# A change to a kernel

A Trainium2 kernel in raw Bass. Each change is traced through the code before it is run; then its result is given, and at the end why.

## The inputs

From the reference program:

~~~python
D_MODEL = 1024
BATCH = 1
SEQ = 256
DEPTH = 1
HEAD_DIM = 128
N_HEADS_MOBA = 8
N_HEADS_GDN = 8
MOBA_WIDTH = N_HEADS_MOBA * HEAD_DIM
GDN_WIDTH = N_HEADS_GDN * HEAD_DIM
MOBA_BLOCK = 256
MOBA_TOPK = 3
MOBA_Q_CHUNK = 32
GDN_CHUNK = 64
CONV_WIDTH = 4
ROPE_THETA = 10000.0
D_FF = -(-8 * D_MODEL // (3 * 256)) * 256
PLE_DIM = 256
EPS = 1e-6
IN_SIZES = (MOBA_WIDTH, MOBA_WIDTH, MOBA_WIDTH, 3 * GDN_WIDTH, GDN_WIDTH,
            N_HEADS_GDN, N_HEADS_GDN, D_MODEL, D_MODEL)
IN_SPLITS = tuple(int(s) for s in np.cumsum(IN_SIZES)[:-1])
IN_WIDTH = int(sum(IN_SIZES))
DEPTH_2 = 2
GRID_W = 64
CTX_LEN = 256
N_MOD = 6
SSD_HEADS = 16
SSD_HEAD_DIM = 64
SSD_INNER = SSD_HEADS * SSD_HEAD_DIM
SSD_GROUPS = 4
SSD_STATE = 128
SSD_CONV = 5
SSD_CHUNK = 128
SSD_BC = SSD_GROUPS * SSD_STATE
SSD_CONV_DIM = SSD_INNER + 2 * SSD_BC
SSD_STATE_COLS = SSD_CONV_DIM + 2 * SSD_HEADS
CF_CH = 1024
CF_KERNEL = 31
AB_IN = SSD_INNER + SSD_STATE_COLS + 2 * CF_CH
HG_HEADS = 8
def setup_inputs(seed=0):
    out = dict(first_inputs(seed))
    for name, value in second_inputs(seed + 1).items():
        if name != "x":
            out[name + "_2"] = value
    return out
def setup_inputs(seed=0):
    import zlib
    import numpy as np
    out = dict(_drawn_inputs(seed))
    spreads = {}
    factors = {'ctx_2': 4.794,
     'c_ctx_2': 3.672,
     'ssd_conv_b_2': 8.0,
     'ssd_d_2': 7.697,
     'ssd_norm_g_2': 3.192,
     'cf_dw_b_2': 8.0,
     'cf_ln_g_2': 4.587,
     'cf_ln_b_2': 27.106,
     'hg_lb_2': 21.544,
     'hg_norm_g_2': 3.378}
    for name, (base, spread) in spreads.items():
        noise = np.random.default_rng([zlib.crc32(name.encode()), seed]).standard_normal(out[name].shape)
        drawn = base * np.exp(spread * noise) if base else spread * noise
        out[name] = jnp.asarray(drawn.astype(out[name].dtype))
    for name, factor in factors.items():
        out[name] = (out[name] * factor).astype(out[name].dtype)
    return out
~~~

## The kernel

This version passes the check below. Parts that the changes do not touch are left out, as marked.

~~~python
from contextlib import ExitStack, contextmanager
from dataclasses import dataclass
import numpy as np
import concourse.bass as bass
from concourse import mybir
F32 = mybir.dt.float32
I32 = mybir.dt.int32
ALU = mybir.AluOpType
ACT = mybir.ActivationFunctionType
AX = mybir.AxisListType
P = 128
D = 1024
# ... lines 13 to 23 left out
EXPERTS = 16
CHOICES = 2
CAP = 64
ITEMS = 32
OVER = 2 * CAP
# ... lines 29 to 34 stand in the diff
    i = np.arange(P)
    f = np.float32
    tri = (i[:, None] <= i[None, :])
    c = {}
    c["ident"] = np.eye(P, dtype=f)
# ... lines 40 to 67 left out
    c["slots"] = np.tile(np.arange(P, dtype=f) % CAP, (P, 1))
# ... lines 69 to 72 left out
    c["before"] = np.tile((k[None, :] < k[:, None]).astype(f).reshape(1, 16), (P, 1))
# ... lines 74 to 108 left out
PIECES, COLS, VTILES = vector_plan()
# ... lines 110 to 152 left out
        self.at = 0
# ... lines 154 to 212 left out
class Kit:
    def __init__(self, nc, hold):
# ... lines 215 to 224 left out
        self.token_rows = nc.dram_tensor("token_rows", (MOST_ROWS, D), F32, kind="Internal").ap()
# ... lines 226 to 235 left out
    def c(self, name, rows=P):
        at, n = CONST_AT[name]
        if name in FIRST_BLOCK_ONLY:
            return self.const_first[0:rows, at - KEPT_WORDS:at - KEPT_WORDS + n]
        return self.const[0:rows, at:at + n]
    def col(self, name, k=0):
        at = COLS[name][k]
        return self.vec[:, at:at + 1]
    def cols(self, name, k, n):
        at = COLS[name][k]
        assert COLS[name][k + n - 1] == at + n - 1
        return self.vec[:, at:at + n]
def turn(kit, groups):
    nc = kit.nc
    with stage(nc, "turned", "copied_v", "copied_a") as (block, turned, copied_v, copied_a):
        @block.tensor
        def _(pe):
            for n, (sources, _) in enumerate(groups):
# ... lines 254 to 256 left out
                for src in sources:
                    rows, width = src.shape
                    last = pe.transpose(kit.bank[n % 4][0:width, at:at + rows], src, kit.c("ident")[0:rows, 0:rows])
                    at += rows
                last.then_inc(turned, 1)
        @block.vector
        def _(dve):
            for n, (sources, dst) in list(enumerate(groups))[0::2]:
                dve.wait_ge(turned, n + 1)
                total = sum(s.shape[0] for s in sources)
# ... lines 267 to 271 left out
        def _(act):
            for n, (sources, dst) in list(enumerate(groups))[1::2]:
                act.wait_ge(turned, n + 1)
                total = sum(s.shape[0] for s in sources)
# ... lines 276 to 279 left out
class NormTail:
# ... lines 281 to 312 left out
    def wait(self, pe, c):
        n = len(self.parts)
        if c in self.by_vector:
            pe.wait_ge(self.by_v, n * sum(1 for b in self.by_vector if b <= c))
        else:
            pe.wait_ge(self.by_a, n * sum(1 for b in range(c + 1) if b not in self.by_vector))
def rmsnorm(kit, x, parts, tiles=DC, width=D, loads=None, prepare=None, root_bank=1, tail=False, whole=None, by_vector_last=(3, 7)):
    nc = kit.nc
    T = x.shape[2]
    FOURTH = T // 4
# ... lines 323 to 325 left out
    with ExitStack() as mem:
# ... lines 327 to 331 left out
        with stage(nc, "squared_a", "squared_v", "summed", "mean_ready", "root_ready", "inverted", "spread", "scaled", "v") as (
# ... lines 333 to 355 left out
            def _(pe):
                for c in order:
                    if c in by_vector:
                        pe.wait_ge(squared_v, sum(1 for b in by_vector if b <= c))
                    else:
                        pe.wait_ge(squared_a, sum(1 for b in range(c + 1) if b not in by_vector))
# ... lines 362 to 653 left out
def moba(kit, qkv, v_tok, y):
    nc = kit.nc
    scale = HD ** -0.5
    with ExitStack() as mem:
# ... lines 658 to 660 left out
        with stage(nc, "scored", "maxed", "exped", "normed", "pt_ready", "pt_copied", "y_ready", "y_copied", "v") as (
                block, scored, maxed, exped, normed, pt_ready, pt_copied, y_ready, y_copied, vsem):
# ... lines 663 to 665 left out
            def _(pe):
# ... lines 667 to 680 left out
                def output(h):
                    o = kit.bank[4 + h % 2]
                    pe.wait_ge(pt_copied, h + 1)
                    if h >= 2:
                        pe.wait_ge(y_copied, h - 1)
# ... lines 686 to 731 left out
            def _(act):
# ... lines 733 to 739 left out
                def copy_output(h):
                    act.wait_ge(y_ready, h + 1)
                    act.copy(y[:, h, :], kit.bank[4 + h % 2][:, 0:SEQ]).then_inc(y_copied, 1)
# ... lines 743 to 830 left out
def attention_beside_project(kit, qkv, vt, y, projection, finish):
# ... lines 832 to 836 left out
    with ExitStack() as mem:
# ... lines 838 to 844 left out
        with stage(nc, "tiles_ready", "evacuated", "swapped", "swap_read", "rotated", "v_turned", "v_copied", "scored", "maxed", "exped",
                   "normed", "pt_ready", "pt_copied", "y_ready", "y_copied", "v") as (
                block, ready, evacuated, swapped, swap_read, rotated, v_turned, v_copied, scored, maxed, exped, normed, pt_ready,
                pt_copied, y_ready, y_copied, vsem):
# ... lines 849 to 855 left out
            def _(pe):
# ... lines 857 to 883 left out
                def output(h):
                    o = kit.bank[4 + h % 2]
                    pe.wait_ge(pt_copied, h + 1)
                    if h >= 2:
                        pe.wait_ge(y_copied, h - 1)
# ... lines 889 to 958 left out
            def _(act):
# ... lines 960 to 964 left out
                def copy_output(h):
                    act.wait_ge(y_ready, h + 1)
                    act.copy(y[:, h, :], kit.bank[4 + h % 2][:, 0:SEQ]).then_inc(y_copied, 1)
# ... lines 968 to 977 left out
    at = (b % 4) * P
# ... lines 979 to 1068 left out
        at, attn = new("a_t", 2), new("attn_t", 2)
# ... lines 1070 to 1261 left out
def gated_hidden(kit, x, T, widths, hidden, zero, norm, ple):
# ... lines 1263 to 1270 left out
    FOURTH = T // 4
    with ExitStack() as mem:
# ... lines 1273 to 1275 left out
        with stage(nc, "pair_ready", "silu_ready", "hidden_ready", "zeroed", "p_loaded", "p_turned", "p_copied", "ple_ready", "ple_copied", "ple_squared",
# ... lines 1277 to 1346 left out
            def _(act):
                act.dma_start(ple.tokens, ple.source.rearrange("(t p) d -> p t d", p=P)).then_inc(p_loaded, 16)
                for n in range(done[-1]):
                    act.wait_ge(pair_ready, n + 1)
                    if n >= 2:
                        act.wait_ge(hidden_ready, n - 1)
# ... lines 1353 to 1361 left out
            def _(dve):
                norm.vector(dve)
                for n in range(done[-1]):
                    dve.wait_ge(silu_ready, n + 1)
                    dve.tensor_tensor(hidden[:, n, :], sg[:, n % 2, :], kit.bank[2 + n % 2][:, 0:T], ALU.mult).then_inc(hidden_ready, 1)
# ... lines 1367 to 1416 left out
def start(kit, inp, const, rows, x, x_out):
    with stage(kit.nc, "rows_zeroed", "const_loaded", "x_loaded", "gain_loaded") as (block, rows_zeroed, const_loaded, x_loaded, gain_loaded):
# ... lines 1419 to 1429 left out
        def _(dve):
            dve.memset(rows[:, :, :], 0.0).then_inc(rows_zeroed, 1)
        @block.scalar
        def _(act):
            act.wait_ge(rows_zeroed, 1)
            act.dma_start(rows[row:row + count, tile, :], rows_of(name, inp[name])[first:first + count]).then_inc(gain_loaded, 16)
# ... lines 1436 to 1438 left out
def start_rest(kit, inp, const, rows, ctx, small):
# ... lines 1440 to 1444 left out
    def scalar(act):
        for name, first, count, tile, row in PIECES[1:]:
            act.dma_start(rows[row:row + count, tile, :], rows_of(name, inp[name])[first:first + count]).then_inc(kit.rest_loaded, 16)
# ... lines 1448 to 1529 left out
CTX, LAT = slice(0, SEQ), slice(SEQ, T2)
# ... lines 1531 to 1537 left out
def expert_unit(inp, layer, e, j):
    w = inp[("moe_w_gate_2", "moe_w_up_2")[j % 2] if j < 4 else "moe_w_down_2"][layer]
    w = w[e] if isinstance(e, int) else w[bass.ds(e, 1)].rearrange("e k n -> (e k) n")
    rows, at = (4 * P, 4 * P * (j // 2)) if j < 4 else (2 * P, 2 * P * (j - 4))
# ... lines 1542 to 1544 left out
def plan_second(feed, inp):
    kpn = lambda w: w.rearrange("(k p) n -> p k n", p=P)
    wide = lambda w, base=0: (lambda i, j: w[:, :, base + WIDE * j:base + WIDE * (j + 1)])
    ab = kpn(inp["ab_w_in_2"][0])
# ... lines 1549 to 1593 left out
        at = AB_XBC + WIDE * i if i < 8 else AB_Z + WIDE * (i - 8)
# ... lines 1595 to 1825 left out
def ssd(kit, inp, hn, xbc, z, out, spare):
    nc = kit.nc
    NT = T2 // P
    with ExitStack() as mem:
        y = hn.rearrange("p c t -> p (c t)").rearrange("p (t d) -> p t d", t=NT)
        with ExitStack() as m2:
# ... lines 1832 to 1896 left out
            with ExitStack() as m3:
# ... lines 1898 to 1900 left out
                with stage(nc, "cb_ready", "cb_copied", "rows_ready", "args_ready", "exp_ready", "m_ready", "xdt_ready",
# ... lines 1902 to 1905 left out
                    def _(pe):
# ... lines 1907 to 1923 left out
                        for q, (t, g) in enumerate(steps):
# ... lines 1925 to 1928 left out
                            if q >= 2:
                                pe.wait_ge(y_copied, q - 1)
# ... lines 1931 to 1965 left out
                    def _(act):
# ... lines 1967 to 1975 left out
                        for q, (t, g) in enumerate(steps):
# ... lines 1977 to 1979 left out
                            act.copy(y[:, t, g * 256:(g + 1) * 256], kit.bank[6 + q % 2][:, 0:256]).then_inc(y_copied, 1)
# ... lines 1981 to 2049 left out
def even_output(kit, y, xbc, z, so, cf, residual, loads):
    nc = kit.nc
    feed = kit.feed
    FOURTH = T2 // 4
    tiles, HALF = 2 * DC, DC // 2
    with ExitStack() as mem:
        sq = mem.enter_context(kit.sb("squares", [P, DC, T2]))
        rstd = mem.enter_context(kit.sb("rstd", [P, FOURTH]))
        with stage(nc, "turned", "skipped", "gated", "squared", "summed", "mean_ready", "root_ready", "inverted", "spread", "scaled", "ready", "evacuated", "v") as (
# ... lines 2059 to 2067 left out
            def _(pe):
                def turns(first):
                    for c in range(first, first + HALF):
                        if c >= HALF:
                            pe.wait_ge(skipped, c - HALF + 1)
# ... lines 2073 to 2147 left out
def route(kit, inp, hn, T, share, tokens, places_of, over_rows, norm):
    nc = kit.nc
    NT = T // P
    with ExitStack() as mem:
# ... lines 2152 to 2170 left out
            v.by(dve.tensor_tensor(ge[:, 0:G], ge[:, 0:G], table("before"), ALU.mult))
# ... lines 2172 to 2229 left out
        with stage(nc, "counted", "v") as (block, counted, vsem):
            before = kit.bank[0][:, 0:NT * 16].rearrange("p (t n) -> p t n", t=NT)
            total = kit.bank[1][:, 0:16]
            fulls = -(-(T - CAP) // over_rows)
# ... lines 2234 to 2242 left out
            def _(dve):
# ... lines 2244 to 2246 left out
                v.by(dve.tensor_scalar(full[:, 0:fulls], kit.c("count")[:, 0:fulls], float(over_rows), CAP + 0.5, ALU.mult, ALU.add))
                v.by(dve.tensor_scalar(first_of[:, :], number, float(CAP), None, ALU.mult))
                v.link(dve, dve.tensor_scalar(delta[:, :], number, -float(CAP), float((EXPERTS - 1) * CAP), ALU.mult, ALU.add))
# ... lines 2250 to 2259 left out
                v.link(dve, dve.scalar_tensor_tensor(over[:, :, :], places[:, :, :], CAP - 0.5, by_token(delta[:, :]), ALU.is_gt, ALU.mult))
# ... lines 2261 to 2278 left out
def experts(kit, T, table, share, tokens, add, inp, layer, places_of, ahead, spare):
# ... lines 2280 to 2282 left out
    HALF, FOURTH = D // 2, DC // 2
    UNITS, RING = EXPERTS * SLOTS, SLOTS + AHEAD
    assert UNITS % RING == 0
    weights, places, start, upto, _, _, _ = share
    most = EXPERTS + max(1, (CHOICES * T - 1) // CAP)
    assert most <= ITEMS
    lane = lambda ab: slice(ab * CAP, (ab + 1) * CAP)
    with ExitStack() as mem:
        new = lambda name, *shape: mem.enter_context(kit.sb(name, [P, *shape]))
        rows = kit.token_rows
        pick = spare[:, 3, 0:NT * CAP].rearrange("p (t n) -> p t n", t=NT)
        weigh, spread = spare[:, 4, 0:T].rearrange("p (t n) -> p t n", t=NT), spare[:, 5, 0:T]
        xt, xg = spare[:, 6, :], new("gathered", FOURTH, 2, CAP)
        sg, hidden, ht, y = new("silu_gate", 256), new("expert_hidden", 256), new("hidden_turned", 2, 2, CAP), new("expert_out", HALF)
# ... lines 2297 to 2299 left out
        which, skipped = new("item_expert", 16), new("skipped_tokens", 16)
        gate_bank, up_bank, x_bank, h_bank, y_bank, w_bank = kit.bank[0:6]
        with stage(nc, "units_used", "rows_written", "row_loaded", "pick_ready", "weigh_ready", "gathered", "xt_copied", "x_turned", "x_copied", "silu_ready",
                   "hidden_ready", "h_turned", "h_copied", "y_copied", "spread_turned", "spread_copied", "scattered", "added", "table_ready", "v",
                   *[f"unit_loaded{j}" for j in range(SLOTS)]) as (
                block, used, rows_written, row_loaded, pick_ready, weigh_ready, gathered, xt_copied, x_turned, x_copied, silu_ready, hidden_ready, h_turned,
                h_copied, y_copied, spread_turned, spread_copied, scattered, added, table_ready, vsem, *unit_loaded):
            def last_over(engine):
                engine.wait_ge(table_ready, 1)
                return engine.value_load(table[0:1, ITEMS:ITEMS + 1], min_val=1, max_val=most - EXPERTS - 1)
            slot = [(feed.taken + j) % SLOTS for j in range(SLOTS)]
            ahead_before = [n - 1 for n in kit.ahead_loads]
            def load_rows(eng, at):
                for ab in range(2):
                    src = rows[at * CAP:(at + 1) * CAP, ab * HALF:(ab + 1) * HALF] if isinstance(at, int) else \
                        rows[bass.ds(at * CAP, CAP), ab * HALF:(ab + 1) * HALF]
                    eng.dma_start(xt[lane(ab), :], src).then_inc(row_loaded, 16)
# ... lines 2317 to 2333 left out
            def _(pool):
                pool.wait_ge(kit.rows_zeroed, 16 * (MOST_ROWS // P))
                for which_row in range(2):
                    for t in range(NT):
                        pool.indirect_dma_start(rows[:, :], bass.IndirectOffsetOnAxis(ap=places_of[:, which_row, t:t + 1], axis=0),
                                                tokens[:, t, :], None).then_inc(rows_written, 16)
            @block.sync
            def _(sp):
# ... lines 2342 to 2348 left out
                e = sp.value_load(table[0:1, EXPERTS:EXPERTS + 1], min_val=0, max_val=EXPERTS - 1)
# ... lines 2350 to 2352 left out
                with sp.Fori(0, last) as i:
                    e = sp.value_load(table[0:1, bass.ds(i + (EXPERTS + 1), 1)], min_val=0, max_val=EXPERTS - 1)
# ... lines 2355 to 2359 left out
            def _(pe):
                by_products = lambda at: isinstance(at, int) and at < BY_PRODUCTS
                def gather(at):
                    pe.wait_ge(pick_ready, at + 1)
                    for t in range(NT):
                        for ab in range(2):
                            last = pe.matmul(x_bank[lane(ab), :], pick[:, t, :], tokens[:, t, ab * HALF:(ab + 1) * HALF],
                                             start=t == 0, stop=t == NT - 1)
                    last.then_inc(gathered, 1)
                def turn_gathered(at, over=None):
                    if by_products(at):
                        pe.wait_ge(xt_copied, at + 1)
                    elif isinstance(at, int):
                        pe.wait_ge(row_loaded, (at - BY_PRODUCTS) * 32 + 32)
                    else:
                        pe.wait_ge(row_loaded, over * 32 + (EXPERTS + 2 - BY_PRODUCTS) * 32)
                    for c in range(FOURTH):
                        last = pe.transpose(x_bank[:, c * P:(c + 1) * P], xt[:, c:HALF:FOURTH], kit.c("ident"))
# ... lines 2378 to 2383 left out
                def gate_up(at, j, over):
                    unit = arrived(pe, at, j, over).rearrange("p (k n) -> p k n", k=4)
                    bank = (gate_bank, up_bank)[j % 2]
                    for k in range(4):
                        for ab in range(2):
                            last = pe.matmul(bank[lane(ab), 0:256], xg[:, k, j // 2, :], unit[:, k, ab * 256:(ab + 1) * 256],
                                             start=j < 2 and k == 0, stop=j >= 2 and k == 3)
                    last.then_inc(used, 1)
                def scatter(item, m):
                    if m == 0:
                        pe.wait_ge(spread_copied, item + 1)
                        pe.wait_ge(y_copied, item + 1)
                    if not isinstance(item, int) or item + m > 0:
                        pe.wait_ge(added, item * 4 + m)
                    for ab in range(2):
                        last = pe.matmul(kit.bank[6 + ab][:, 0:T], y[lane(ab), m * P:(m + 1) * P], spread[lane(ab), :], start=True, stop=True)
                    last.then_inc(scattered, 1)
                def turn_hidden(at):
                    pe.wait_ge(hidden_ready, at + 1)
                    for b in range(2):
                        last = pe.transpose(h_bank[:, b * P:(b + 1) * P], hidden[:, b:256:2], kit.c("ident"))
                    last.then_inc(h_turned, 1)
                def down(at, j, over):
                    if j == 0:
                        pe.wait_ge(h_copied, at + 1)
                    unit = arrived(pe, at, 4 + j, over).rearrange("p (k n) -> p k n", k=2)
                    for b in range(2):
                        for ab in range(2):
                            last = pe.matmul(y_bank[lane(ab), :], ht[:, b, j, :], unit[:, b, ab * HALF:(ab + 1) * HALF],
                                             start=j == 0 and b == 0, stop=j == 1 and b == 1)
                    last.then_inc(used, 1)
                def item(at, former, over=None):
# ... lines 2416 to 2420 left out
                    if isinstance(at, int) and by_products(at + 1):
# ... lines 2422 to 2429 left out
                for at in range(EXPERTS):
                    item(at, at - 1 if at else None)
                last = last_over(pe)
                with pe.Fori(0, last + 1) as i:
                    item(i + EXPERTS, i + (EXPERTS - 1), i)
                pe.wait_ge(row_loaded, last * 32 + 32 * (EXPERTS + 3 - BY_PRODUCTS))
                for m in range(4):
                    scatter(last + EXPERTS, m)
            @block.scalar
            def _(act):
                by_products = lambda at: isinstance(at, int) and at < BY_PRODUCTS
                def copy_gathered(at):
                    act.wait_ge(gathered, at + 1)
                    act.copy(xt[:, :], x_bank[:, :]).then_inc(xt_copied, 1)
                def copy_turned(at):
                    act.wait_ge(x_turned, at + 1)
                    act.copy(xg[:, :, :, :].rearrange("p c a s -> p (c a s)"), x_bank[:, :]).then_inc(x_copied, 1)
                    if not by_products(at + 1):
                        if isinstance(at, int) and at + 1 == BY_PRODUCTS:
                            act.wait_ge(rows_written, 16 * 2 * NT)
                        load_rows(act, at + 1)
                def item(at):
                    act.wait_ge(used, at * SLOTS + 3)
                    act.activation(sg[:, :], gate_bank[:, 0:256], ACT.Silu).then_inc(silu_ready, 1)
                    if isinstance(at, int) and by_products(at + 1):
                        copy_gathered(at + 1)
                    act.wait_ge(h_turned, at + 1)
                    act.copy(ht[:, :, :, :].rearrange("p b a s -> p (b a s)"), h_bank[:, 0:256]).then_inc(h_copied, 1)
# ... lines 2458 to 2461 left out
                    act.copy(y[:, :], y_bank[:, :]).then_inc(y_copied, 1)
                copy_gathered(0)
                copy_turned(0)
                for at in range(EXPERTS):
                    item(at)
                last = last_over(act)
                with act.Fori(0, last + 1) as i:
                    item(i + EXPERTS)
            @block.vector
            def _(dve):
                v = Signal(vsem)
                place_of = lambda t, at: places[:, t, at:at + 1] if isinstance(at, int) else lists[:, t, 1, bass.ds(at, 1)]
                weight_of = lambda t, at: weights[:, t, at:at + 1] if isinstance(at, int) else lists[:, t, 0, bass.ds(at, 1)]
                def choose(at):
                    for t in range(NT):
                        ins = dve.tensor_scalar(pick[:, t, :], kit.c("count")[:, 0:CAP], place_of(t, at), None, ALU.is_equal)
                    ins.then_inc(pick_ready, 1)
# ... lines 2479 to 2486 left out
                def overflow_table():
# ... lines 2488 to 2497 left out
                    v.by(dve.tensor_copy(table[:, EXPERTS:ITEMS], which[:, :]))
                    v.by(dve.tensor_scalar(table[:, ITEMS:ITEMS + 1], upto[:, 15:16], 2.0, 1.0, ALU.max, ALU.subtract))
                    v.link(dve, dve.tensor_tensor(skipped[:, :], number, skipped[:, :], ALU.subtract))
                    v.link(dve, dve.tensor_scalar(skipped[:, :], skipped[:, :], float(CAP), float(CAP), ALU.mult, ALU.add))
                    for w, of_expert in enumerate((weights, places)):
# ... lines 2503 to 2505 left out
                        v.link(dve, dve.tensor_reduce(lists[:, :, w, EXPERTS:ITEMS], part[:, :], AX.X, ALU.add))
                    v.link(dve, dve.tensor_tensor(lists[:, :, 1, EXPERTS:ITEMS], lists[:, :, 1, EXPERTS:ITEMS],
                                                  skipped[:, :].unsqueeze(1).broadcast_to([P, NT, 16]), ALU.subtract))
                    dve.nop().then_inc(table_ready, 1)
                def item(at, former):
                    if isinstance(at, int) and at + 1 < BY_PRODUCTS:
                        dve.wait_ge(gathered, at + 1)
# ... lines 2513 to 2521 left out
                    dve.tensor_tensor(hidden[:, :], sg[:, :], up_bank[:, 0:256], ALU.mult).then_inc(hidden_ready, 1)
# ... lines 2523 to 2525 left out
                for at in range(EXPERTS):
# ... lines 2527 to 2530 left out
                with dve.Fori(0, last + 1) as i:
                    item(i + EXPERTS, i + (EXPERTS - 1))
                for m in range(4):
                    add_scattered(last + EXPERTS, m)
def experts_by_rows(kit, T, table, share, tokens, add, inp, layer, places_of, ahead, spare):
# ... lines 2536 to 2538 left out
    HALF, FOURTH = D // 2, DC // 2
    UNITS, RING = EXPERTS * SLOTS, SLOTS + AHEAD
    assert UNITS % RING == 0
    weights, places, start, upto, parts, high, low = share
    most_over = CHOICES * T // (CAP + 1)
    assert most_over < ITEMS - EXPERTS
    OVER_AT = EXPERTS * CAP
    kit.rows_back += 1
    lane = lambda ab: slice(ab * CAP, (ab + 1) * CAP)
    with ExitStack() as mem:
        new = lambda name, *shape: mem.enter_context(kit.sb(name, [P, *shape]))
        rows = kit.token_rows
# ... lines 2551 to 2553 left out
        pick, which, same, pair = new("pick_rows", NT, CAP), new("item_expert", 16), new("is_row", NT, 2, 16), new("weight_pair", NT, 2)
        member, part = sg[:, 256:512].rearrange("p (m n) -> p m n", m=16), hidden[:, 256:512].rearrange("p (m n) -> p m n", m=16)
        back = ahead[:, 0:NT, :].rearrange("p t (w n) -> p t w n", w=2)
        gate_bank, up_bank, x_bank, x_bank_over, h_bank = kit.bank[0:5]
        y_bank = kit.bank[5:7]
        xg_home = xg[:, 0:HALF].rearrange("p (c a s) -> p c a s", c=FOURTH, a=2)
        xg_over = xg.rearrange("p (c s) -> p c s", c=DC)
# ... lines 2561 to 2580 stand in the diff
            def load_main(eng, j, src):
                dst = feed.buf[:, slot[j], :].rearrange("p (k n) -> p k n", k=src.shape[1])
                eng.dma_start(dst, src).then_inc(unit_loaded[j], 16)
            def arrived(pe, at, j):
                turn, place = divmod(at * SLOTS + j, RING)
# ... lines 2586 to 2597 left out
            def _(pool):
                pool.wait_ge(kit.rows_zeroed, 16 * (MOST_ROWS // P))
                for which_row in range(2):
                    for t in range(NT):
                        pool.indirect_dma_start(rows[:, :], bass.IndirectOffsetOnAxis(ap=places_of[:, which_row, t:t + 1], axis=0),
                                                tokens[:, t, :], None).then_inc(rows_written, 16)
                pool.wait_ge(all_stored, 1)
                for t in range(NT):
                    for which_row in range(2):
                        pool.indirect_dma_start(back[:, t, which_row, :], None, rows[:, :],
                                                bass.IndirectOffsetOnAxis(ap=places_of[:, which_row, t:t + 1], axis=0)).then_inc(kit.row_back[2 * t + which_row], 16)
            @block.sync
            def _(sp):
# ... lines 2611 to 2617 left out
                e = sp.value_load(table[0:1, EXPERTS:EXPERTS + 1], min_val=0, max_val=EXPERTS - 1)
# ... lines 2619 to 2621 left out
                with sp.Fori(0, last) as i:
                    e = sp.value_load(table[0:1, bass.ds(i + (EXPERTS + 1), 1)], min_val=0, max_val=EXPERTS - 1)
                    for j in range(SLOTS):
                        sp.wait_ge(over_used, i * SLOTS + (j + 1))
                        load_main(sp, j, expert_unit(inp, layer, e, j))
                feed.run_ahead(sp, SLOTS, lambda j: sp.wait_ge(over_used, last * SLOTS + (j + 1)))
# ... lines 2628 to 2634 stand in the diff
                                             start=t == 0, stop=t == NT - 1)
# ... lines 2636 to 2644 stand in the diff
                def gate_up(at, j):
                    unit = arrived(pe, at, j).rearrange("p (k n) -> p k n", k=4)
                    bank = (gate_bank, up_bank)[j % 2]
                    for k in range(4):
                        for ab in range(2):
                            last = pe.matmul(bank[lane(ab), 0:256], xg_home[:, k, j // 2, :], unit[:, k, ab * 256:(ab + 1) * 256],
                                             start=j < 2 and k == 0, stop=j >= 2 and k == 3)
                    last.then_inc(used, 1)
                def down(at, j):
                    unit = arrived(pe, at, 4 + j).rearrange("p (k n) -> p k n", k=2)
                    for b in range(2):
                        for ab in range(2):
                            last = pe.matmul(y_bank[at % 2][lane(ab), :], ht_home[:, b, j, :], unit[:, b, ab * HALF:(ab + 1) * HALF],
                                             start=j == 0 and b == 0, stop=j == 1 and b == 1)
                    last.then_inc(used, 1)
                def turn_over(loaded):
                    pe.wait_ge(over_row_loaded, loaded)
                    for ab in range(2):
                        for c in range(FOURTH):
                            last = pe.transpose((x_bank, x_bank_over)[ab][:, c * P:(c + 1) * P], xt[:, ab * HALF + c:(ab + 1) * HALF:FOURTH], kit.c("ident"))
                    last.then_inc(over_turned, 1)
                def gate_up_over(i, j):
# ... lines 2667 to 2670 left out
                    last.then_inc(over_used, 1)
                def down_over(i, j):
# ... lines 2673 to 2676 left out
                    for b in range(2):
                        for ab in range(2):
                            last = pe.matmul(y_bank[ab][:, :], ht_over[:, 2 * j + b, :], unit[:, b, ab * HALF:(ab + 1) * HALF],
                                             start=j == 0 and b == 0, stop=j == 1 and b == 1)
                    last.then_inc(over_used, 1)
                gather(0)
                turn_gathered(0)
                for at in range(EXPERTS):
# ... lines 2685 to 2687 left out
                    if by_products(at + 1):
                        gather(at + 1)
                    if at + 1 < EXPERTS:
# ... lines 2691 to 2693 left out
                    pe.wait_ge(hidden_ready, at + 1)
                    for b in range(2):
                        turned = pe.transpose(h_bank[:, b * P:(b + 1) * P], hidden[:, b:256:2], kit.c("ident"))
                    turned.then_inc(h_turned, 1)
                    if at >= 2:
                        pe.wait_ge(y_copied, at - 1)
                    pe.wait_ge(h_copied, at + 1)
# ... lines 2701 to 2703 left out
                with pe.Fori(0, last + 1) as i:
                    pe.wait_ge(over_copied, i * 2 + 2)
# ... lines 2706 to 2715 left out
                pe.wait_ge(over_row_loaded, last * 16 + 48)
                pe.wait_ge(over_copied, last * 2 + 4)
# ... lines 2718 to 2720 left out
                    pe.wait_ge(summed, t + 1)
                    for c in range(DC):
                        at = (c % 2) * 2 * P + (t % 2) * P
                        turned = pe.transpose(kit.bank[first_bank + c // 2][:, at:at + P], back[:, t, 1, c * P:(c + 1) * P], kit.c("ident"))
                    turned.then_inc(tokens_turned, 1)
# ... lines 2726 to 2732 stand in the diff
                def copy_turned(at):
                    act.wait_ge(x_turned, at + 1)
# ... lines 2735 to 2741 stand in the diff
                    else:
                        load_over(rows[OVER_AT:OVER_AT + P, :])
                def copy_turned_over(n, next_rows):
                    act.wait_ge(over_turned, n)
                    for ab in range(2):
                        act.copy(xg[:, ab * HALF:(ab + 1) * HALF], (x_bank, x_bank_over)[ab][:, :]).then_inc(over_copied, 1)
# ... lines 2748 to 2750 left out
                for at in range(EXPERTS):
                    act.wait_ge(used, at * SLOTS + 3)
                    act.activation(sg[:, 0:256], gate_bank[:, 0:256], ACT.Silu).then_inc(silu_ready, 1)
                    if by_products(at + 1):
                        copy_gathered(at + 1)
                    if at + 1 < EXPERTS:
                        copy_turned(at + 1)
                    else:
# ... lines 2759 to 2765 stand in the diff
                    act.wait_ge(over_used, i * SLOTS + 3)
# ... lines 2767 to 2778 stand in the diff
                    act.wait_ge(kit.row_back[2 * t], 16 * kit.rows_back)
                    act.activation(back[:, t, 0, :], back[:, t, 0, :], ACT.Identity, bias=kit.c("count")[:, 0:1], scale=pair[:, t, 0:1]).then_inc(weighed, 1)
            @block.vector
            def _(dve):
                v = Signal(vsem)
                def choose(at):
                    for t in range(NT):
                        ins = dve.tensor_scalar(pick[:, t, :], kit.c("count")[:, 0:CAP], places[:, t, at:at + 1], None, ALU.is_equal)
                    ins.then_inc(pick_ready, 1)
                def overflow_table():
# ... lines 2789 to 2796 left out
                    v.by(dve.tensor_copy(table[:, EXPERTS:ITEMS], which[:, :]))
# ... lines 2798 to 2800 left out
                    for w, row in enumerate((high, low)):
                        v.link(dve, dve.tensor_tensor(same[:, :, w, :], parts[:, :, w, :], row[:, :].unsqueeze(2).broadcast_to([P, NT, 16]), ALU.is_equal))
                        v.link(dve, dve.tensor_tensor(same[:, :, w, :], same[:, :, w, :], weights[:, :, :], ALU.mult))
                        dve.tensor_reduce(pair[:, :, w], same[:, :, w, :], AX.X, ALU.add).then_inc(pair_ready, 1)
# ... lines 2805 to 2811 stand in the diff
                    dve.tensor_tensor(hidden[:, 0:256], sg[:, 0:256], up_bank[:, 0:256], ALU.mult).then_inc(hidden_ready, 1)
                    dve.wait_ge(h_turned, at + 1)
# ... lines 2814 to 2820 stand in the diff
                    if at == 4:
                        weight_pairs()
                dve.wait_ge(y_copied, EXPERTS)
                dve.nop().then_inc(over_y_by_v, 1)
                last = last_over(dve)
                with dve.Fori(0, last + 1) as i:
                    dve.wait_ge(over_silu, i + 1)
                    dve.wait_ge(over_used, i * SLOTS + 4)
                    dve.tensor_tensor(hidden[:, :], sg[:, :], up_bank[:, :], ALU.mult).then_inc(over_hidden, 1)
# ... lines 2830 to 2836 stand in the diff
                    for c in chunks:
                        add(dve, half, c, kit.bank[4 * half + c // 2][:, (c % 2) * 2 * P:(c % 2) * 2 * P + 2 * P])
                dve.wait_ge(pair_ready, 2)
                for t in range(NT):
                    dve.wait_ge(weighed, t + 1)
# ... lines 2842 to 2846 left out
def hgrn2(kit, x2, hn, out, norm):
# ... lines 2848 to 2854 left out
    with ExitStack() as mem:
# ... lines 2856 to 2873 left out
        with stage(nc, "tile_ready", "evacuated", "shifted", "lower_exp", "f_ready", "log_ready", "rel_ready", "exp_ready",
# ... lines 2875 to 3063 left out
            def _(pe):
# ... lines 3065 to 3078 left out
                def tile(i):
                    room(VBLOCKS + i)
                    if i >= 3 * HEADS:
                        c = i - 3 * HEADS
                        key, lane, cols = ("g", c // 2), c % 2, LAT
                    else:
                        h, kind = i // 3, i % 3
                        key, lane, cols = (kind, h // 2), h % 2, LAT if kind == 2 else slice(0, T2)
# ... lines 3087 to 3089 left out
                    for k in range(DC):
                        last = pe.matmul(bank, units[key][:, k, lane * P:(lane + 1) * P], hn[:, k, cols], start=k == 0, stop=k == DC - 1)
# ... lines 3092 to 3157 left out
def second_block(kit, inp, x2, out_dram):
    nc = kit.nc
    with ExitStack() as mem:
# ... lines 3161 to 3220 left out
        route(kit, inp, hn[:, :, 0:SEQ], SEQ, share, tokens, places_of, CAP, norm)
# ... lines 3222 to 3225 left out
        rows = new("out_tokens", 2, D)
        turn(kit, [([hn[:, c + j, t * P:(t + 1) * P] for j in range(4)], rows[:, t, c * P:(c + 4) * P])
                   for t in range(2) for c in (0, 4)])
        with stage(nc, "stored") as (block, stored):
            @block.sync
            def _(sp):
                sp.dma_start(out_dram[0].rearrange("(t p) d -> p t d", p=P), rows[:, :, :]).then_inc(stored, 16)
                sp.wait_ge(stored, 16)
def build(nc, inp, const, out):
    with ExitStack() as mem:
# ... lines 3236 to 3240 left out
        small = {name: (mem.enter_context(kit.sb(name, [P, *shape])), src) for name, shape, src in (
# ... lines 3242 to 3244 left out
            ("router_w", (DC, EXPERTS), kpn(inp["router_w_2"])),
            ("router_b", (EXPERTS,), inp["router_b_2"].rearrange("(o n) -> o n", o=1).broadcast_to([P, EXPERTS])),
# ... lines 3247 to 3254 left out
        with ExitStack() as early:
# ... lines 3256 to 3258 left out
            rows = zg[:, 16:16 + VTILES // 2, :].rearrange("p c (a n) -> p (c a) n", n=P)
            start(kit, inp, const, rows, x, lambda c: h[:, c:c + 2, :])
# ... lines 3261 to 3288 left out
~~~

## The check

Each version is built for the chip and then run in the instruction-level simulator with its race detector on. The run must end, and the outputs must be finite and agree with the reference within bounds. A version can fail by a data race, a semaphore race, a deadlock, NaN or inf, wrong values, a read of memory that it has not written, or a refusal by the build. The simulator fills memory that was never written with NaN and refuses most reads of bytes that still belong to an earlier tile.

## Change 1, to the kernel above

~~~diff
--- before.py
+++ after.py
@@ -29,6 +29,7 @@
 MOST_ROWS = EXPERTS * CAP + (ITEMS - EXPERTS + 1) * OVER
 AHEAD = 10
 BY_PRODUCTS = 2
+GATHERED = (0, 1, 3, 5, 7, 9, 11, 13)
 GRID_W = 64
 ROWS = SEQ // GRID_W
 def constant_table():
@@ -2561,20 +2562,23 @@
         ht_home = ht[:, 0:256].rearrange("p (b a s) -> p b a s", b=2, a=2)
         ht_over = ht[:, :].rearrange("p (b s) -> p b s", b=4)
         with stage(nc, "units_used", "rows_written", "row_loaded", "pick_ready", "gathered", "xt_copied", "x_turned", "x_copied", "silu_ready",
-                   "hidden_ready", "h_turned", "h_copied", "y_copied", "y_stored", "over_used", "over_row_loaded", "over_turned", "over_copied",
+                   "hidden_ready", "h_turned", "h_copied", "y_copied", "y_stored", "y_stored_odd", "over_used", "over_row_loaded", "over_turned", "over_copied",
                    "over_silu", "over_hidden", "over_h_turned", "over_h_copied", "over_y_by_v", "over_y_by_a", "all_stored", "pair_ready", "weighed",
                    "summed", "tokens_turned", "table_ready", "v",
                    *[f"unit_loaded{j}" for j in range(SLOTS)]) as (
                 block, used, rows_written, row_loaded, pick_ready, gathered, xt_copied, x_turned, x_copied, silu_ready,
-                hidden_ready, h_turned, h_copied, y_copied, y_stored, over_used, over_row_loaded, over_turned, over_copied,
+                hidden_ready, h_turned, h_copied, y_copied, y_stored_even, y_stored_odd, over_used, over_row_loaded, over_turned, over_copied,
                 over_silu, over_hidden, over_h_turned, over_h_copied, over_y_by_v, over_y_by_a, all_stored, pair_ready, weighed,
                 summed, tokens_turned, table_ready, vsem, *unit_loaded):
             def last_over(engine):
                 engine.wait_ge(table_ready, 1)
                 return engine.value_load(table[0:1, ITEMS:ITEMS + 1], min_val=1, max_val=most_over - 1)
+            y_stored = (y_stored_even, y_stored_odd)
             slot = [(feed.taken + j) % SLOTS for j in range(SLOTS)]
             ahead_before = [n - 1 for n in kit.ahead_loads]
-            by_products = lambda at: at < BY_PRODUCTS
+            by_products = lambda at: at in GATHERED
+            nth = lambda at: sum(1 for b in GATHERED if b <= at)
+            loaded_by = lambda at: 32 * (at + 1 - nth(at))
             def load_rows(eng, at):
                 for ab in range(2):
                     eng.dma_start(xt[lane(ab), 0:HALF], rows[at * CAP:(at + 1) * CAP, ab * HALF:(ab + 1) * HALF]).then_inc(row_loaded, 16)
@@ -2628,7 +2632,7 @@
             @block.tensor
             def _(pe):
                 def gather(at):
-                    pe.wait_ge(pick_ready, at + 1)
+                    pe.wait_ge(pick_ready, nth(at))
                     for t in range(NT):
                         for ab in range(2):
                             last = pe.matmul(x_bank[lane(ab), :], pick[:, t, :], tokens[:, t, ab * HALF:(ab + 1) * HALF],
@@ -2636,9 +2640,9 @@
                     last.then_inc(gathered, 1)
                 def turn_gathered(at):
                     if by_products(at):
-                        pe.wait_ge(xt_copied, at + 1)
+                        pe.wait_ge(xt_copied, nth(at))
                     else:
-                        pe.wait_ge(row_loaded, (at - BY_PRODUCTS) * 32 + 32)
+                        pe.wait_ge(row_loaded, loaded_by(at))
                     for c in range(FOURTH):
                         last = pe.transpose(x_bank[:, c * P:(c + 1) * P], xt[:, c:HALF:FOURTH], kit.c("ident"))
                     last.then_inc(x_turned, 1)
@@ -2726,7 +2730,7 @@
             @block.scalar
             def _(act):
                 def copy_gathered(at):
-                    act.wait_ge(gathered, at + 1)
+                    act.wait_ge(gathered, nth(at))
                     act.copy(xt[:, 0:HALF], x_bank[:, :]).then_inc(xt_copied, 1)
                 def load_over(row):
                     act.dma_start(xt[:, :], row).then_inc(over_row_loaded, 16)
@@ -2735,7 +2739,7 @@
                     act.copy(xg[:, 0:HALF], x_bank[:, :]).then_inc(x_copied, 1)
                     if by_products(at + 1):
                         return
-                    if at + 1 == BY_PRODUCTS:
+                    if at + 1 < EXPERTS and loaded_by(at + 1) == 32:
                         act.wait_ge(rows_written, 16 * 2 * NT)
                     if at + 1 < EXPERTS:
                         load_rows(act, at + 1)
@@ -2759,7 +2763,7 @@
                         copy_turned_over(1, rows[OVER_AT + P:OVER_AT + 2 * P, :])
                     act.wait_ge(y_copied, at + 1)
                     for ab in range(2):
-                        act.dma_start(rows[at * CAP:(at + 1) * CAP, ab * HALF:(ab + 1) * HALF], y[at % 2][lane(ab), 0:HALF]).then_inc(y_stored, 16)
+                        act.dma_start(rows[at * CAP:(at + 1) * CAP, ab * HALF:(ab + 1) * HALF], y[at % 2][lane(ab), 0:HALF]).then_inc(y_stored[at % 2], 16)
                 act.nop().then_inc(over_y_by_a, 1)
                 last = last_over(act)
                 with act.Fori(0, last + 1) as i:
@@ -2767,12 +2771,13 @@
                     act.activation(sg[:, :], gate_bank[:, :], ACT.Silu).then_inc(over_silu, 1)
                     copy_turned_over(i + 2, rows[bass.ds(i * P + (OVER_AT + 2 * P), P), :])
                     act.wait_ge(over_used, i * SLOTS + 6)
-                    act.wait_ge(y_stored, i * 16 + 32 * EXPERTS)
+                    act.wait_ge(y_stored_even, i * 16 + 16 * EXPERTS)
                     act.copy(y[0][:, HALF:D], y_bank[1][:, :]).then_inc(over_y_by_a, 1)
                     act.wait_ge(over_y_by_v, i + 2)
                     act.wait_ge(over_y_by_a, i + 2)
-                    act.dma_start(rows[bass.ds(i * P + OVER_AT, P), :], y[0]).then_inc(y_stored, 16)
-                act.wait_ge(y_stored, last * 16 + (32 * EXPERTS + 16))
+                    act.dma_start(rows[bass.ds(i * P + OVER_AT, P), :], y[0]).then_inc(y_stored_even, 16)
+                act.wait_ge(y_stored_even, last * 16 + (16 * EXPERTS + 16))
+                act.wait_ge(y_stored_odd, 16 * EXPERTS)
                 act.nop().then_inc(all_stored, 1)
                 act.wait_ge(pair_ready, 2)
                 for t in range(NT):
@@ -2805,7 +2810,7 @@
                 choose(0)
                 for at in range(EXPERTS):
                     if by_products(at + 1):
-                        dve.wait_ge(gathered, at + 1)
+                        dve.wait_ge(gathered, nth(at + 1) - 1)
                         choose(at + 1)
                     dve.wait_ge(silu_ready, at + 1)
                     dve.wait_ge(used, at * SLOTS + 4)
@@ -2814,7 +2819,7 @@
                     dve.tensor_copy(ht[:, 0:256], h_bank[:, 0:256]).then_inc(h_copied, 1)
                     dve.wait_ge(used, at * SLOTS + 6)
                     if at >= 2:
-                        dve.wait_ge(y_stored, 32 * (at - 1))
+                        dve.wait_ge(y_stored[at % 2], 32 * (at // 2))
                     dve.tensor_copy(y[at % 2][:, 0:HALF], y_bank[at % 2][:, :]).then_inc(y_copied, 1)
                     if at == 3:
                         overflow_table()
@@ -2830,7 +2835,7 @@
                     dve.wait_ge(over_h_turned, i + 1)
                     dve.tensor_copy(ht[:, :], h_bank[:, :]).then_inc(over_h_copied, 1)
                     dve.wait_ge(over_used, i * SLOTS + 6)
-                    dve.wait_ge(y_stored, i * 16 + 32 * EXPERTS)
+                    dve.wait_ge(y_stored_even, i * 16 + 16 * EXPERTS)
                     dve.tensor_copy(y[0][:, 0:HALF], y_bank[0][:, :]).then_inc(over_y_by_v, 1)
                 def add_half(half, chunks):
                     dve.wait_ge(tokens_turned, 2 * half + 2)
~~~

### Trace

1. The hunks, in order.
 - `GATHERED = (0, 1, 3, 5, 7, 9, 11, 13)` is a new constant.
 - The stage gains `"y_stored_odd"`. The unpacked names become `y_stored_even, y_stored_odd`, and `y_stored` becomes a tuple. `by_products`, `nth` and `loaded_by` are redefined in `experts_by_rows`.
 - PE `gather` waits on `pick_ready` at `nth(at)`.
 - PE `turn_gathered` waits on `xt_copied` at `nth(at)` or `row_loaded` at `loaded_by(at)`.
 - Scalar `copy_gathered` waits on `gathered` at `nth(at)`.
 - Scalar `copy_turned` has a new guard on the `rows_written` wait.
 - Scalar stores of `y` increment `y_stored[at % 2]`.
 - The scalar overflow loop and tail use the even semaphore, plus one wait on the odd one.
 - Vector `choose` waits on `gathered` at `nth(at + 1) - 1`.
 - The vector y copies wait on `y_stored[at % 2]`, and on `y_stored_even` in the overflow loop.

2. Names and unpacking. The string list runs `"y_copied", "y_stored", "y_stored_odd", "over_used"`, and the tuple runs `y_copied, y_stored_even, y_stored_odd, over_used`. The positions agree, so no later semaphore shifts. `y_stored` is bound before the block functions are built. A wait on plain `y_stored` in an omitted line would now receive a tuple; every printed use is converted, and the omitted lines cannot be checked. `experts` still reads `BY_PRODUCTS`, which remains. One more semaphore is needed; the Trainium skill gives 256 per NeuronCore, and this stage names about forty.

3. Counts. `nth` is 1 at 0, 2 at 1, 2 at 2, 3 at 3, 3 at 4, 4 at 5, 8 at 13, 8 at 14 and 8 at 15. The loaded experts are 2, 4, 6, 8, 10, 12, 14 and 15. `loaded_by(2)` = 32*(3-2) = 32, `loaded_by(4)` = 64, `loaded_by(12)` = 32*(13-7) = 192, `loaded_by(14)` = 224 and `loaded_by(15)` = 256. `load_rows` issues two DMAs of 16, which is 32 per loaded expert, so each wait equals the running total through that expert.

4. Can a `row_loaded` wait be met by a mixture of loads? `load_rows(4)` is issued in `copy_turned(3)` after `act.wait_ge(x_turned, 4)`. PE reached that transpose only after `turn_gathered(2)`, whose wait for 32 had passed. For 14 and 15, `copy_turned(14)` issues the load of 15 after `x_turned` 15, which follows the wait at 224. Every value is the full total outstanding, so all DMAs counted must have landed.

5. Do `pick` and `pick_ready` agree? `choose(0)` gives 1. Vector trip 0 waits `gathered` 1 and runs `choose(1)`, giving 2. Trip 1 skips, since 2 is not in the tuple. Trip 2 waits `gathered` at nth(3)-1 = 2, then `choose(3)` gives 3. Trip 12 waits nth(13)-1 = 7 and gives 8. `gather(3)` waits 3 and `gather(13)` waits 8. Each overwrite of `pick` follows the previous gather's last matmul; the increment is on that matmul, and the Trainium skill's TensorE page says matmuls complete in program order. The WAR closes there.

6. `x_bank`. In PE trip 2, `gather(3)` writes `x_bank`, whose previous reader is `act.copy(xg[:, 0:HALF], x_bank[:, :])` for expert 2. `gate_up(2)` reads `xg`, so PE must hold `x_copied` of 3 before it; the wait itself is in an omitted line, but trip 0 with `gather(1)` has the same shape and needs the same wait, at its own count. `copy_gathered(3)` waits `gathered` 3 before reading. `turn_gathered(3)` waits `xt_copied` 3 before overwriting the bank. No two engines are in the bank at once.

7. `xt` now alternates between ACT copies and DMAs. Does a copy overwrite rows still being read? Scalar trip 1 runs `copy_turned(2)`, which waits `x_turned` 3; then `by_products(3)` returns without a load. Scalar trip 2 runs `copy_gathered(3)` and writes `xt`: the transposes of expert 2 are complete through that `x_turned`, and its DMAs landed before those transposes. Then `copy_turned(3)` waits `x_turned` 4, and `load_rows(4)` overwrites `xt` after the read of 3. Last trips: `copy_gathered(13)` in trip 12, load of 14 in `copy_turned(13)`, load of 15 in `copy_turned(14)`, and `load_over` in `copy_turned(15)` after `x_turned` 16. Nothing writes `xt` while it is in use.

8. Does the `rows_written` wait survive? `copy_turned(0)` returns because 1 is gathered. `copy_turned(1)` has `at + 1` = 2, not gathered, with `loaded_by(2)` = 32, so `act.wait_ge(rows_written, 16 * 2 * NT)` is issued. This is in scalar trip 0, before the first store to `rows[0:CAP]`, so pool's scatter cannot overwrite an output. `loaded_by(3)` is also 32, but `by_products(3)` returns first. At 15 the guard `at + 1 < EXPERTS` is false and the branch goes to `load_over`.

9. Do the newly gathered experts read live data? `gather(13)` reads `tokens` much later than before. No printed line in this function writes `tokens`: `back` is `ahead[:, 0:NT, :]`, `load_main` writes to `feed.buf`, and `pick` has its own allocation. The places of `xt`, `xg`, `sg`, `hidden`, `ht` and `y` are in omitted lines. Up to the end of trip 0 the writes of `xt`, `xg`, `sg`, `hidden`, `ht` and `y[0]` have no printed wait on `rows_written` before them, while pool still reads `tokens`, so an overlap with those writes would already be a race. `places` is likewise only read in printed lines; part of `overflow_table`, run at `at == 3`, is omitted.

10. Are the values the same? `choose` compares column `at` of `places` with the counts, which gives the row selection for any expert as it does for 0 and 1. An unused slot gives zeros. The gather writes partitions 0-63 and 64-127 as separate accumulation groups, in disjoint quadrants, which the Trainium skill's PSUM page treats as independent. No new operand kind appears.

11. The output semaphores. Even experts 0 to 14 are eight times 32 = 256 = `16 * EXPERTS`, and the odd ones likewise. Vector at 2 waits even 32, which is store 0. At 3 it waits odd 32, store 1. At 8 it waits even 128, stores 0, 2, 4 and 6. At 15 it waits odd 224, stores 1 to 13. Store 2 is issued only after `y_copied` 3, which follows vector's wait for store 0, so both halves of store 0 must have landed. The split therefore removes any mixing with the neighbouring expert's store.

12. The overflow loop. At i = 0 both engines wait even 256, all even stores; at i = 1 they wait 272, after one overflow store. After last + 1 trips the total is 256 + 16*(last + 1), equal to `last * 16 + (16 * EXPERTS + 16)`. The odd wait of 256 precedes `all_stored`, so pool's gathers from `rows` see every odd output. `y[1]` is not rewritten in the printed loop, so dropping the odd count from the loop waits leaves nothing exposed.

13. Is there a cycle? In trip 2 PE needs `choose(3)`, which vector issues after its copy of y for expert 1. That copy needs `used` 12, from `down(1)` in PE's own trip 1, as the placement after `h_copied` suggests. Scalar in trip 2 waits `gathered` 3, and needs nothing from vector beyond that choose before it. Vector trip 4 waits even 64, store 2, issued at the end of scalar trip 2; that needs only `y_copied` 3. The later trips repeat this, and `overflow_table` at trip 3 only delays `choose(5)`.

14. No fault is found. The riskiest new access is `copy_gathered(3)` writing `xt` after a DMA-loaded expert; `act.wait_ge(x_turned, at + 1)` in the preceding `copy_turned(2)` closes it. What remains is the omitted lines about `y_stored`, `places` and the lifetime of `tokens`. The forecast is a pass.

Verdict before the run: it passes the check (chance of passing: 90 in 100).

### Result

The version passed the check. It also gave the right result on a Trainium2 chip.

## Why change 1 passed

A near version failed with a semaphore race:

~~~text
SemaphoreRace: DVE (I-11543) waits for semaphore $158 y_stored_1 >= 32, which can be met by Activation (I-11297) (incremented it to 16), Activation (I-11298) (incremented it to 32) and also by Activation (I-11304) (incremented it to 48), Activation (I-11305) (incremented it to 64): on hardware the wait may pass after either.
~~~

From that version to this one:

~~~diff
--- before.py
+++ after.py
@@ -2563,10 +2563,10 @@
         ht_over = ht[:, :].rearrange("p (b s) -> p b s", b=4)
         with stage(nc, "units_used", "rows_written", "row_loaded", "pick_ready", "gathered", "xt_copied", "x_turned", "x_copied", "silu_ready",
-                   "hidden_ready", "h_turned", "h_copied", "y_copied", "y_stored", "over_used", "over_row_loaded", "over_turned", "over_copied",
+                   "hidden_ready", "h_turned", "h_copied", "y_copied", "y_stored", "y_stored_odd", "over_used", "over_row_loaded", "over_turned", "over_copied",
                    "over_silu", "over_hidden", "over_h_turned", "over_h_copied", "over_y_by_v", "over_y_by_a", "all_stored", "pair_ready", "weighed",
                    "summed", "tokens_turned", "table_ready", "v",
                    *[f"unit_loaded{j}" for j in range(SLOTS)]) as (
                 block, used, rows_written, row_loaded, pick_ready, gathered, xt_copied, x_turned, x_copied, silu_ready,
-                hidden_ready, h_turned, h_copied, y_copied, y_stored, over_used, over_row_loaded, over_turned, over_copied,
+                hidden_ready, h_turned, h_copied, y_copied, y_stored_even, y_stored_odd, over_used, over_row_loaded, over_turned, over_copied,
                 over_silu, over_hidden, over_h_turned, over_h_copied, over_y_by_v, over_y_by_a, all_stored, pair_ready, weighed,
                 summed, tokens_turned, table_ready, vsem, *unit_loaded):
@@ -2574,4 +2574,5 @@
                 engine.wait_ge(table_ready, 1)
                 return engine.value_load(table[0:1, ITEMS:ITEMS + 1], min_val=1, max_val=most_over - 1)
+            y_stored = (y_stored_even, y_stored_odd)
             slot = [(feed.taken + j) % SLOTS for j in range(SLOTS)]
             ahead_before = [n - 1 for n in kit.ahead_loads]
@@ -2763,5 +2764,5 @@
                     act.wait_ge(y_copied, at + 1)
                     for ab in range(2):
-                        act.dma_start(rows[at * CAP:(at + 1) * CAP, ab * HALF:(ab + 1) * HALF], y[at % 2][lane(ab), 0:HALF]).then_inc(y_stored, 16)
+                        act.dma_start(rows[at * CAP:(at + 1) * CAP, ab * HALF:(ab + 1) * HALF], y[at % 2][lane(ab), 0:HALF]).then_inc(y_stored[at % 2], 16)
                 act.nop().then_inc(over_y_by_a, 1)
                 last = last_over(act)
@@ -2771,10 +2772,11 @@
                     copy_turned_over(i + 2, rows[bass.ds(i * P + (OVER_AT + 2 * P), P), :])
                     act.wait_ge(over_used, i * SLOTS + 6)
-                    act.wait_ge(y_stored, i * 16 + 32 * EXPERTS)
+                    act.wait_ge(y_stored_even, i * 16 + 16 * EXPERTS)
                     act.copy(y[0][:, HALF:D], y_bank[1][:, :]).then_inc(over_y_by_a, 1)
                     act.wait_ge(over_y_by_v, i + 2)
                     act.wait_ge(over_y_by_a, i + 2)
-                    act.dma_start(rows[bass.ds(i * P + OVER_AT, P), :], y[0]).then_inc(y_stored, 16)
-                act.wait_ge(y_stored, last * 16 + (32 * EXPERTS + 16))
+                    act.dma_start(rows[bass.ds(i * P + OVER_AT, P), :], y[0]).then_inc(y_stored_even, 16)
+                act.wait_ge(y_stored_even, last * 16 + (16 * EXPERTS + 16))
+                act.wait_ge(y_stored_odd, 16 * EXPERTS)
                 act.nop().then_inc(all_stored, 1)
                 act.wait_ge(pair_ready, 2)
@@ -2818,5 +2820,5 @@
                     dve.wait_ge(used, at * SLOTS + 6)
                     if at >= 2:
-                        dve.wait_ge(y_stored, 32 * (at - 1))
+                        dve.wait_ge(y_stored[at % 2], 32 * (at // 2))
                     dve.tensor_copy(y[at % 2][:, 0:HALF], y_bank[at % 2][:, :]).then_inc(y_copied, 1)
                     if at == 3:
@@ -2834,5 +2836,5 @@
                     dve.tensor_copy(ht[:, :], h_bank[:, :]).then_inc(over_h_copied, 1)
                     dve.wait_ge(over_used, i * SLOTS + 6)
-                    dve.wait_ge(y_stored, i * 16 + 32 * EXPERTS)
+                    dve.wait_ge(y_stored_even, i * 16 + 16 * EXPERTS)
                     dve.tensor_copy(y[0][:, 0:HALF], y_bank[0][:, :]).then_inc(over_y_by_v, 1)
                 def add_half(half, chunks):
~~~

The easiest place to break is the reuse of `y` two experts later. Store 1 needs only `y_copied` 2, and vector trip 1 waits for no store, so stores 0 and 1 can be in flight together.

In the near version vector trip 2 waited for 32 on one `y_stored`. The message names Activation I-11297 and I-11298 (likely the halves of store 0) and I-11304 and I-11305 (likely store 1): increments of both could make up 32.

Here `.then_inc(y_stored[at % 2], 16)` separates them. Store 2, next on the even semaphore, needs `y_copied` 3, and vector signals that only after `dve.wait_ge(y_stored[at % 2], 32 * (at // 2))` at `at` = 2.

The passing kernel had the shared semaphore. Likely protection there: `load_rows` of expert 3 followed store 0 on the scalar queue, and PE waited for that load before `used` could reach 18 (partly left-out lines). Gathering expert 3 drops that load.

The rule comes from the message. The Trainium skill's DMA page agrees: two in-flight DMAs sharing a semaphore can fill each other's count, and each engine's increment lands after its earlier writes.

The trace in hindsight. Step 11 decided it: "Store 2 is issued only after `y_copied` 3, which follows vector's wait for store 0", so the even wait for 32 has one source.

Step 13 is false in "only delays `choose(5)`": `overflow_table()` also precedes the rest of vector trip 4, such as the product into `hidden`. It adds no cycle.

Steps 2, 6, 9 and 13 leaned on left-out lines (other uses of `y_stored`, the `x_copied` wait, buffer places, the position of `down(1)`). The pass settles those doubts for the simulated program, and the chip run gave the right result.

To carry over. When a change replaces DMA loads by compute, check whether those loads' waits also showed that an earlier store on the same rings had read its source; if two such stores share a semaphore, check that the second's increments are ordered after the wait for the first or after the first's increments.
